# A change to a kernel

A Trainium2 kernel in raw Bass. Each change is traced through the code before it is run; then its result is given, and at the end why.

## The inputs

From the reference program:

~~~python
D_MODEL = 1024
BATCH = 1
SEQ = 256
DEPTH = 2
N_MIXERS = 3
HEAD_DIM = 64
DIFF_HEADS = D_MODEL // (2 * HEAD_DIM)
ATTN_QBLOCK = 128
DIL_HEADS = D_MODEL // HEAD_DIM
DIL_PATTERNS = ((128, 1), (512, 4), (2048, 16))
DIL_QBLOCK = 64
RWKV_HEADS = D_MODEL // HEAD_DIM
DECAY_LORA = 64
AAA_LORA = 64
GATE_LORA = 128
MEM_LEN = 256
XATT_HEADS = 4
D_FF = 2816
CONV_WIDTH = 3
ALPHA = (2 * DEPTH) ** 0.25
BETA = (8 * DEPTH) ** -0.25
LN_EPS = 1e-5
GN_EPS = 64e-5
NEG_INF = -1e30
N_A = len(range(0, DEPTH, N_MIXERS))
N_B = len(range(1, DEPTH, N_MIXERS))
N_C = len(range(2, DEPTH, N_MIXERS))
GRID_W = 64
CTX_LEN = 256
N_MIXERS_2 = 2
EPS = 1e-6
SSD_EXPAND = 2
D_INNER = SSD_EXPAND * D_MODEL
SSD_HEADDIM = 64
SSD_HEADS = D_INNER // SSD_HEADDIM
SSD_GROUPS = 8
SSD_HPG = SSD_HEADS // SSD_GROUPS
SSD_STATE = 128
SSD_CONV_K = 5
SSD_CHUNK = 64
SSD_GN = SSD_GROUPS * SSD_STATE
SSD_CONV_DIM = D_INNER + 2 * SSD_GN
SSD_PROJ_DIM = D_INNER + SSD_CONV_DIM + 2 * SSD_HEADS
def setup_inputs(seed=0):
    out = dict(first_inputs(seed))
    for name, value in second_inputs(seed + 1).items():
        if name != "x":
            out[name + "_2"] = value
    return out
def setup_inputs(seed=0):
    import zlib
    import numpy as np
    out = dict(_drawn_inputs(seed))
    spreads = {}
    factors = {'diff_lambda': 5.956, 'ssd_d_skip_2': 8.0}
    for name, (base, spread) in spreads.items():
        noise = np.random.default_rng([zlib.crc32(name.encode()), seed]).standard_normal(out[name].shape)
        drawn = base * np.exp(spread * noise) if base else spread * noise
        out[name] = jnp.asarray(drawn.astype(out[name].dtype))
    for name, factor in factors.items():
        out[name] = (out[name] * factor).astype(out[name].dtype)
    return out
~~~

## The kernel

This version passes the check below. Parts that the changes do not touch are left out, as marked.

~~~python
import math
from contextlib import ExitStack, contextmanager
import concourse.bass as bass
import numpy as np
from concourse import mybir
F32 = mybir.dt.float32
F32R = mybir.dt.float32r
I32 = mybir.dt.int32
ALU = mybir.AluOpType
ACT = mybir.ActivationFunctionType
AX = mybir.AxisListType
P = 128
D = 1024
T = 256
NT = T // P
KC = D // P
# ... lines 17 to 19 left out
FC = FF // P
# ... lines 21 to 81 left out
    ROW[_name] = slice(_at, _at + _n)
    _at += _n
NROW = _at
LNROWS = 14
MORE_SEMS = ["in_ctx", "in_wdt", "mod_ready", "n_ready", "abs_ready", "e_ready", "dA_ready",
# ... lines 87 to 93 stand in the diff
    def __init__(self, eng, sems):
        self.eng, self.sems = eng, sems
        self.n, self.local, self.per, self.i = {}, {}, None, None
    def now(self, key):
        base = self.n.get(key, 0)
        if self.per is None:
            return base
        step = self.per.get(key, 0)
        here = base + self.local.get(key, 0)
        return here + self.i * step if step else here
    def up(self, key, k=1):
        if self.per is None:
            self.n[key] = self.n.get(key, 0) + k
        else:
            assert key in self.per, f"{key} is not declared for this loop"
            self.local[key] = self.local.get(key, 0) + k
        return self.now(key)
    @contextmanager
    def rounds(self, count, per):
        with self.eng.Fori(0, count) as i:
            self.i, self.per, self.local = i, per, {}
            yield i
            assert self.local == per, (self.local, per)
        self.i, self.per = None, None
        for key, k in per.items():
            self.n[key] = self.n.get(key, 0) + k * count
    def took(self, name, k=1):
        return self.up(("took", name), k)
    def own(self, name):
        return self.up(("own", name))
    def filled(self, b):
        return self.up(("bank", b))
    def freed(self, b):
        return self.up(("freed", b))
def build(nc, slabs, x_in, xT_in, memT_in, ctx_in, pt_in, row_in, ln_in, wdt_in, out):
    with ExitStack() as ctx:
        def sb(name, shape, dt=F32):
            return ctx.enter_context(nc.sbuf_tensor(name, shape, dt))
# ... lines 132 to 135 left out
        S = {name: ctx.enter_context(nc.semaphore(name)) for name in SEMS}
        landed = [ctx.enter_context(nc.semaphore(f"slab_landed{s}")) for s in range(RING)]
        full = {r: [ctx.enter_context(nc.semaphore(f"full_{r}{b}")) for b in range(8)]
                for r in ("act", "dve")}
        free = {r: [ctx.enter_context(nc.semaphore(f"free_{r}{b}")) for b in range(8)]
                for r in ("act", "dve")}
        bank = [ctx.enter_context(nc.psum_tensor(f"bank{b}", [P, 512], F32)) for b in range(8)]
# ... lines 143 to 151 left out
        ident = sb("ident", [P, P])
# ... lines 153 to 160 left out
        small = sb("small", [P, 576])
# ... lines 162 to 165 left out
        arena = sb("arena", [P, 28672])
        def cut(at, *dims):
            n = int(np.prod(dims))
            assert at + n <= 28672, (at, dims)
            v = arena[:, at:at + n]
            if len(dims) == 2:
                return v.rearrange("p (a b) -> p a b", a=dims[0])
            if len(dims) == 3:
                return v.rearrange("p (a b c) -> p a b c", a=dims[0], b=dims[1])
            return v
        st_bn = small[:, 0:24].rearrange("p (t s c) -> p t s c", t=2, s=2)
        st_mv = small[:, 24:28].rearrange("p (t c) -> p t c", t=2)
        st_var = small[:, 28:30]
        st_rstd = small[:, 30:32]
        neg_half = small[:, 32:34]
        nlam = small[:, 34:35]
        lam2 = small[:, 35:39]
        mx = small[:, 40:56]
        nmx = small[:, 56:72]
        sm = small[:, 72:88]
        rs = small[:, 88:104]
# ... lines 187 to 193 stand in the diff
        epsb = small[:, 568:569]
        sub_col = small[:, 230:231]
        qscale = small[:, 184:192]
        tok_i = small[:, 192:200].bitcast(I32)
        tok_f = small[:, 200:206]
        sq = small[:, 206:210].rearrange("p (s t) -> p s t", s=2)
        var2 = small[:, 210:212]
        rstd2 = small[:, 212:214]
        dcol = small[:, 232:248]
# ... lines 203 to 213 left out
        xP = cut(2048, XH, 512)
        xPT = cut(14336, XH, 512)
        gqT = cut(0, 24, T)
        gkT = cut(6144, 24, T)
        gvN = cut(12288, NT, 3 * D)
# ... lines 219 to 225 stand in the diff
        xn = [cut(at, NT, D) for at in (8192, 12288, 4096, 12288)]
        def part(name, at, *dims):
            return nc.alloc_sbuf_tensor_at(name, [P, *dims], F32R, offset=at)
        w_lo = part("w_lo", ring_at, RING, SLAB)
        w_hi = part("w_hi", arena_at + 4 * 20480, RING, SLAB)
        x_hi = part("x_hi", arena_at + 4 * 18432, KC, T)
# ... lines 232 to 249 left out
        junk = [cut(at, D) for at in (10240, 11264, 12288)]
# ... lines 251 to 261 left out
        w_half = [part(f"w_half{at}", arena_at + 4 * at, KC, P)
                  for at in (12288, 13312, 18432, 19456, 20480, 21504)]
# ... lines 264 to 300 left out
        def modulation(v, L, layer):
            v.wait_ge(full["dve"][4], L.filled(4))
# ... lines 303 to 306 left out
            v.wait_ge(free["dve"][4], L.freed(4))
# ... lines 308 to 389 left out
        def more_vector(v, L, step, network, split_x, by_chunks, norm_stats, norm_scale):
# ... lines 391 to 407 left out
            def residual(n, after, bias=False, by_row=None):
                for b in (0, 1, 2, 3) if n == 0 else (0, 1):
                    v.wait_ge(free["act"][b], marks["gate"][n][b])
                if bias:
                    v.wait_ge(S["in_ln"], 16 * 7)
                for tt in range(NT):
                    for h in range(2):
                        b = 2 * tt + h
                        c = slice(h * 512, (h + 1) * 512)
                        v.wait_ge(full["dve"][b], L.filled(b))
                        t = dist[:, h, :]
                        if bias:
                            v.tensor_tensor(t, bank[b][:, :], bias_row[:, c], ALU.add) \
                                .then_inc(free["dve"][b], 1)
                            v.wait_ge(free["dve"][b], L.freed(b))
# ... lines 423 to 428 left out
                        elif by_row is not None:
# ... lines 430 to 433 left out
                            v.wait_ge(free["dve"][b], L.freed(b))
                        else:
                            v.tensor_tensor(t, bank[b][:, :], gate_row[:, c], ALU.mult) \
                                .then_inc(free["dve"][b], 1)
                            v.wait_ge(free["dve"][b], L.freed(b))
                        v.tensor_tensor(x[:, tt, c], x[:, tt, c], t, ALU.add) \
                            .then_inc(S["res_ready"], 1)
                        v.wait_ge(S["res_ready"], L.own("res_ready"))
# ... lines 442 to 460 left out
            for q in range(4):
                v.wait_ge(free["act"][4 + q], marks["ctxT"][4 + q])
# ... lines 463 to 479 left out
            for q in range(4):
                v.wait_ge(free["act"][4 + q], marks["latT"][4 + q])
# ... lines 482 to 493 left out
            def steps_of_time():
                u, m, z, z2, s, e = tmp
                v.wait_ge(full["dve"][7], L.filled(7))
# ... lines 497 to 499 left out
                v.wait_ge(free["dve"][7], L.freed(7))
# ... lines 501 to 521 left out
            def sums_of_time():
                v.wait_ge(full["dve"][5], L.filled(5))
                v.tensor_copy(cumN, bank[5][:, 0:256]).then_inc(free["dve"][5], 1)
                v.wait_ge(free["dve"][5], L.freed(5))
# ... lines 526 to 528 left out
                v.wait_ge(full["dve"][6], L.filled(6))
# ... lines 530 to 532 left out
                v.wait_ge(free["dve"][6], L.freed(6))
# ... lines 534 to 550 left out
            for j in range(24):
# ... lines 552 to 558 left out
                v.wait_ge(free["dve"][b], L.freed(b))
            for b in range(4, 8):
                v.wait_ge(free["act"][b], marks["xs"][b])
            def states(g):
                if g >= 4:
                    v.wait_ge(free["act"][4 + g % 4], marks["states"][4 + g % 4] + g // 4)
# ... lines 565 to 579 left out
            for j in range(4):
# ... lines 581 to 587 left out
                v.wait_ge(free["dve"][j], L.freed(j))
# ... lines 589 to 591 left out
            def inputs_of(g):
                v.wait_ge(full["dve"][6], L.filled(6))
# ... lines 594 to 602 left out
                v.wait_ge(free["dve"][6], L.freed(6))
            def masked_scores(g):
# ... lines 605 to 613 left out
                v.wait_ge(free["dve"][2], L.freed(2))
            def bounded(q):
                b = q % 2
                v.wait_ge(full["dve"][b], L.filled(b))
# ... lines 618 to 623 left out
            def head(q):
# ... lines 625 to 630 left out
                v.wait_ge(free["act"][q % 2], marks["heads_act"][q % 2] + q // 2 + 1)
# ... lines 632 to 634 left out
            def combine(g):
                b, y = 4 + g % 2, ring_y[g % 2]
                v.wait_ge(full["dve"][b], L.filled(b))
# ... lines 638 to 645 left out
                v.wait_ge(free["dve"][b], L.freed(b))
                zb = (3, 7)[g % 2]
                v.wait_ge(free["act"][zb], marks["heads_act"][zb] + g // 2 + 1)
                v.tensor_tensor(y, y, ring_z[g % 2], ALU.mult).then_inc(S["yz_ready"], 1)
                v.wait_ge(S["yz_ready"], L.own("yz_ready"))
            def split_y(g):
                v.wait_ge(S["y_hi"], L.took("y_hi"))
# ... lines 653 to 679 left out
            v.wait_ge(full["dve"][6], L.filled(6))
            v.tensor_scalar(sq[:, 0, :], bank[6][:, 0:NT], -2.0, None, ALU.mult) \
                .then_inc(free["dve"][6], 1)
            v.wait_ge(free["dve"][6], L.freed(6))
# ... lines 684 to 692 left out
            for j in range(KC):
                v.wait_ge(free["act"][j % 4], marks["pw1"][j % 4] + j // 4 + 1)
# ... lines 695 to 720 left out
            for tt in range(NT):
                for b in (4 + 2 * tt, 5 + 2 * tt):
                    v.wait_ge(free["act"][b], marks["vN"][b])
# ... lines 724 to 745 left out
        def context(a, L, copy_out, hi, at):
            if at == 3:
# ... lines 748 to 753 left out
                a.activation(wdt2[:, :, 0:64], wdt, ACT.Copy).then_inc(S["wdt_hi"], 1)
            if at == 8:
                a.wait_ge(S["mod_ready"], L.took("mod_ready"))
                for q in range(4):
                    a.wait_ge(full["act"][4 + q], L.filled(4 + q))
# ... lines 759 to 768 left out
        def more_scalar(a, L, copy_out, proj_T, proj_N, x_to_T, network, hi):
            def mod_out(dst, scale, bias, chunks=KC, func=ACT.Identity):
                for at in range(0, chunks, 8):
                    for q in range(4):
                        a.wait_ge(full["act"][4 + q], L.filled(4 + q))
# ... lines 774 to 808 left out
            for tt in range(NT):
                a.wait_ge(S["x_ready"], marks["x_ready"] + 2 * (tt + 1))
# ... lines 811 to 816 left out
            for j in range(24 + 2):
                if j == 1:
                    copy_out(7, dtT[:, T:2 * T], bank[7][:, 0:T])
                if j < 24:
                    a.wait_ge(full["act"][j % 4], L.filled(j % 4))
# ... lines 822 to 838 left out
                if j < 24:
                    a.wait_ge(free["dve"][j % 4], marks["conv"][j % 4] + j // 4 + 1)
# ... lines 841 to 844 left out
            for j in range(4):
                a.wait_ge(full["act"][j], L.filled(j))
# ... lines 847 to 853 left out
                a.wait_ge(free["dve"][j], marks["conv"][j] + 7)
# ... lines 855 to 859 left out
            def turned(g):
# ... lines 861 to 863 left out
                for c in range(2):
                    a.activation(yT_hi[:, 2 * g + c, :], ring_y[g % 2][:, c, :], ACT.Copy,
                                 scale=pt[:, snw + c:snw + c + 1]) \
                        .then_inc(S["y_hi" if c else "a_step"], 1)
            def across_scores(g):
                a.wait_ge(full["act"][2], L.filled(2))
# ... lines 870 to 872 left out
            def gate_of(g):
                zb = (3, 7)[g % 2]
                a.wait_ge(full["act"][zb], L.filled(zb))
# ... lines 876 to 920 left out
            def row_squares(n):
                for tt in range(NT):
                    for h in range(2):
                        c = slice(h * 512, (h + 1) * 512)
                        a.wait_ge(S["res_ready"], L.took("res_ready"))
# ... lines 926 to 940 left out
            a.wait_ge(S["hT_ready"], L.now("hidden"))
# ... lines 942 to 947 left out
            for j in range(KC):
                if j + 2 < KC:
                    hi("pw1", j + 2)
                a.wait_ge(full["act"][j % 4], L.filled(j % 4))
# ... lines 952 to 975 left out
        def more_tensor(pe, L, free_of, frees, fill, slab, begun, col_T, col_T_split, col_N, rows,
                        rows_split, tokens_to_T, project, for_rounds, mark, split_pairs):
            def to_T(src, chunks=KC, between=None):
                for at in range(0, chunks, 8):
                    for b_ in (4, 5, 6, 7):
                        pe.wait_ge(free_of(b_), frees(b_))
# ... lines 982 to 994 left out
            def gate(layer, part):
                for b_ in (0, 1):
                    pe.wait_ge(free_of(b_), frees(b_))
# ... lines 998 to 1037 left out
            def turn(src, tt):
                if tt == 0:
                    for b_ in (4, 5, 6, 7):
                        pe.wait_ge(free_of(b_), frees(b_))
# ... lines 1042 to 1066 left out
            for b_ in (0, 1, 2, 3):
                pe.wait_ge(free_of(b_), frees(b_))
            marks["conv"] = mark("dve")
            for j in range(24 + 2):
# ... lines 1071 to 1086 left out
                if j == 6:
                    pe.wait_ge(S["dA_ready"], L.took("dA_ready"))
                    pe.wait_ge(S["consts"], L.took("consts", 4))
                    for b_ in (5, 6):
                        pe.wait_ge(free_of(b_), frees(b_))
                    for n, (stream, masks) in enumerate([(2, (0, 1)), (0, (3, 2))]):
                        for tt in range(NT):
                            for d, mk in enumerate(masks):
                                at = n * 128 + tt * 64 + 32 * d
# ... lines 1096 to 1135 left out
            for b_ in (0, 1, 2, 3, 4, 5, 6, 7):
                pe.wait_ge(free_of(b_), frees(b_))
# ... lines 1138 to 1148 left out
            def gate_part(g, j):
                zb, ch = (3, 7)[g % 2], j // 2
# ... lines 1151 to 1210 left out
            for b_ in (0, 1, 2, 3):
                pe.wait_ge(free_of(b_), frees(b_))
# ... lines 1213 to 1288 left out
            for b_ in (4, 5, 6, 7):
                pe.wait_ge(free_of(b_), frees(b_))
# ... lines 1291 to 1295 left out
        marks = {}
# ... lines 1297 to 1304 left out
        def _(pe):
            L = Ledger(pe, S)
            last = {}
            def free_of(b):
                return free[last.get(b, "act")][b]
            def frees(b):
                return L.now((last.get(b, "act"), b))
            def fill(ins, b, first, then=None):
                ins.then_inc(full[first][b], 1)
                last[b] = then or first
                L.up((last[b], b))
# ... lines 1316 to 1349 left out
            def col_T_half(stage, u, ch, b, src=(x_hi, x_lo), used_up=False, waits=None):
# ... lines 1351 to 1359 left out
                for k in range(KC):
                    if waits and ch == 0 and k in waits:
# ... lines 1362 to 1371 left out
            def col_T_split(stage, u, b, src=(x_hi, x_lo), used_up=False, waits=None):
                for ch in range(2):
                    col_T_half(stage, u, ch, b, src, used_up, waits)
# ... lines 1375 to 1393 left out
            def rows_split(stage, src=(h_hi, h_lo), n_slabs=FC // 2, ready=("hT_ready", 2), hook=None):
                for b_ in (0, 1, 2, 3):
                    pe.wait_ge(free_of(b_), frees(b_))
                def tile(j, tt, ks, hs, begins):
                    s = (FIRST[stage] + j) % RING
                    wh = w_hi[:, s, :].rearrange("p (k c) -> p k c", k=2)
                    wl = w_lo[:, s, :].rearrange("p (k c) -> p k c", k=2)
                    t = slice(tt * P, (tt + 1) * P)
                    for k in ks:
                        sh, sl = src[0][:, 2 * j + k, t], src[1][:, 2 * j + k, t]
                        first, end = j == 0 and k == 0, j == n_slabs - 1 and k == 1
                        for n, (st, w) in enumerate([(sh, wh), (sh, wl), (sl, wh)]):
                            for h in hs:
                                ins = pe.matmul(bank[2 * tt + h][:, :], st,
                                                w[:, k, h * 512:(h + 1) * 512],
                                                start=(first and n == 0), stop=(end and n == 2))
                                begun(ins, begins and k == ks[0] and n == 0 and h == hs[0])
                                if end and n == 2:
                                    fill(ins, 2 * tt + h, "dve")
                def ready_for(j):
                    if hook:
                        hook(j)
                    if ready == "bank":
                        pe.wait_ge(free_of(4 + j), frees(4 + j))
                    elif ready:
                        pe.wait_ge(S[ready[0]], L.took(*ready))
                    pair(stage, j)
                last_two = (n_slabs - 2, n_slabs - 1)
                for j in range(n_slabs - 2):
                    ready_for(j)
                    for k in range(2):
                        for tt in range(NT):
                            tile(j, tt, (k,), (0, 1), k == 0 and tt == 0)
                for j in last_two:
                    ready_for(j)
                    tile(j, 0, (0, 1), (0, 1), j == last_two[0])
                tile(last_two[0], 1, (0, 1), (0, 1), False)
                for h in range(2):
                    tile(last_two[1], 1, (0, 1), (h,), h == 0)
            def rows(stage, n, src):
                for b_ in (0, 1, 2, 3):
                    pe.wait_ge(free_of(b_), frees(b_))
# ... lines 1436 to 1492 left out
            def cross(layer):
                project_split("T", f"xq{layer}", turned_x())
                for b_ in (0, 1, 2, 3):
                    pe.wait_ge(free_of(b_), frees(b_))
                for h in range(XH):
                    b = 4 + h
                    pe.wait_ge(free_of(b), frees(b))
                    for tt in range(NT):
                        for c in range(2):
                            ins = pe.matmul(bank[b][:, tt * T:(tt + 1) * T],
                                            qT[:, 2 * h + c, tt * P:(tt + 1) * P],
                                            xkT[layer][:, 2 * h + c, :], start=(c == 0), stop=(c == 1))
                    ins.then_inc(full["dve"][b], 1)
                for h in range(XH):
                    pe.wait_ge(S["a_ready"], L.took("a_ready"))
                    for mt in range(NT):
                        for tt in range(NT):
                            ins = pe.transpose(bank[h][:, mt * T + tt * P:mt * T + (tt + 1) * P],
                                               xP[:, h, tt * T + mt * P:tt * T + (mt + 1) * P],
                                               ident[:, :])
# ... lines 1513 to 1522 left out
                rows_split(f"xwo{layer}", (x_hi, x_lo), 4, "bank")
            def turn_ctx(j):
                if j == 4:
                    for b in (4, 5, 6, 7):
                        pe.wait_ge(free_of(b), frees(b))
                    pe.wait_ge(S["n_ready"], L.took("n_ready", NT))
                    for q in range(4):
                        for c in range(2):
                            for tt in range(NT):
                                k = 2 * q + c
                                ins = pe.transpose(
                                    bank[4 + q][:, c * T + tt * P:c * T + (tt + 1) * P],
                                    ctxN[:, tt, k * P:(k + 1) * P], ident[:, :])
                        fill(ins, 4 + q, "act")
                    marks["ctxT"] = {b: L.now(("act", b)) for b in range(8)}
            def ada(stage, u, r, i=0, last_one=False):
                w = slab(stage, u, i).rearrange("p (k c) -> p k c", k=KC)
                b = 5 + r % 2
                pe.wait_ge(free_of(b), frees(b))
                for k in range(KC):
                    q = 32 * (k % 4)
# ... lines 1544 to 1559 stand in the diff
                    pe.wait_ge(S["sc_ready"], L.took("sc_ready"))
# ... lines 1561 to 1586 stand in the diff
            pe.wait_ge(free_of(4), frees(4))
            fill(pe.transpose(bank[4][:, 0:P], row[:, ROW["subln"]], ident[:, :]), 4, "dve")
            project_split("T", "dk")
            project_split("N", "dv")
            for b_ in (0, 1, 2, 3):
                pe.wait_ge(free_of(b_), frees(b_))
            marks["pv"] = L.now(("act", 2))
            pe.wait_ge(S["mem_split"], L.took("mem_split"))
            def turn_head(g):
# ... lines 1596 to 1600 left out
                for tt in range(NT):
                    ins = pe.transpose(bank[4 + g % 4][:, tt * P:(tt + 1) * P],
                                       oN[:, tt, g * P:(g + 1) * P], ident[:, :])
                ins.then_inc(full["act"][4 + g % 4], 1)
            for h in range(DIFF_HEADS + 3):
# ... lines 1606 to 1617 left out
                if h >= 3:
                    g = h - 3
                    for b_ in (g % 2, 2):
                        pe.wait_ge(free_of(b_), frees(b_))
# ... lines 1622 to 1650 left out
            turned = turned_x()
# ... lines 1652 to 1655 left out
            for b_ in (0, 1, 2, 3):
                pe.wait_ge(free_of(b_), frees(b_))
# ... lines 1658 to 1672 left out
            for q in range(pairs + 3):
# ... lines 1674 to 1689 left out
                if q >= 3:
# ... lines 1691 to 1697 left out
                    at = 0
# ... lines 1699 to 1711 left out
            for b_ in (6, 7):
                pe.wait_ge(free_of(b_), frees(b_))
# ... lines 1714 to 1724 left out
        def _(pool):
# ... lines 1726 to 1741 left out
            pool.memset(ident[:, :], 0.0).then_inc(S["g_step"], 1)
# ... lines 1743 to 1778 left out
            def los(stage, first, slabs_per):
                at = lambda n: n * slabs_per + slabs_per - 1
# ... lines 1781 to 1790 left out
            def rstd_of_head(g):
                pool.wait_ge(S["var_o"], g + 1)
                pool.tensor_tensor(rs16[:, 2 * g:2 * g + 2], ss16[:, 2 * g:2 * g + 2],
                                   half16[:, 0:2], ALU.pow).then_inc(S["rstd_o"], 1)
# ... lines 1795 to 1846 left out
        def _(v):
# ... lines 1848 to 1851 left out
            def norm_stats(tt, rows):
                for h in range(2):
                    part = x[:, tt, h * 512:(h + 1) * 512]
                    v.wait_ge(full["dve"][2 * tt + h], L.filled(2 * tt + h))
# ... lines 1856 to 1858 left out
                    v.wait_ge(free["dve"][2 * tt + h], L.freed(2 * tt + h))
# ... lines 1860 to 1886 left out
            def cross():
                for h in range(XH):
                    v.wait_ge(full["dve"][4 + h], L.filled(4 + h))
                    s = bank[4 + h][:, :].rearrange("p (t k) -> p t k", t=NT)
                    m = slice(2 * h, 2 * h + 2)
                    step(v.tensor_reduce(mx[:, m], s, AX.X, ALU.max))
# ... lines 1893 to 1908 left out
            def gated(i, u, conv):
                b = u
                v.wait_ge(free["act"][b], L.up(("raw", b)))
                gate, val = raw[:, u, 0:T], raw[:, u, T:2 * T]
                j = i * 4 + u
                if conv is not None:
                    w = lambda t: pt_col(PT[f"cw{conv}"].start + t * FC, j)
                    p = pre[:, u, :]
                    step(v.tensor_scalar(p, gate, w(1), pt_col(PT[f"cb{conv}"].start, j), ALU.mult,
# ... lines 1918 to 1920 left out
                    v.scalar_tensor_tensor(out=p[:, 0:T - 1], in0=gate[:, 1:T], scalar=w(2),
                                           in1=p[:, 0:T - 1], op0=ALU.mult, op1=ALU.add) \
                                               .then_inc(S["pre_ready"], 1)
                    v.wait_ge(S["pre_ready"], L.own("pre_ready"))
                v.wait_ge(S["act_ready"], L.took("act_ready"))
                step(v.tensor_tensor(act[:, u, :], act[:, u, :], val, ALU.mult))
                step(v.tensor_copy(h_hi[:, j, :], act[:, u, :]))
# ... lines 1928 to 1933 stand in the diff
            def split_mem():
                v.wait_ge(S["in_mem"], 16)
                step(v.tensor_copy(m_hi[:, :, :], sideT))
                v.tensor_tensor(m_lo[:, :, :], sideT, m_hi[:, :, :].bitcast(F32), ALU.subtract) \
                    .then_inc(S["mem_split"], 1)
                v.wait_ge(S["mem_split"], L.own("mem_split"))
            def split_x(stage, pieces):
                for b, p in pieces:
                    if stage == "dq":
                        v.wait_ge(S["in_xT"], 16)
                    else:
                        v.wait_ge(free["act"][b], marks["x" + stage][b])
                    step(v.tensor_copy(x_hi[p], xT[p]))
                    v.tensor_tensor(x_lo[p], xT[p], x_hi[p].bitcast(F32), ALU.subtract) \
                        .then_inc(S["x_split"], 1)
                    v.wait_ge(S["x_split"], L.own("x_split"))
            def split_turned(by_class=False):
                for tt in range(NT):
                    for q in range(2):
# ... lines 1953 to 1960 left out
                        v.wait_ge(S["x_hi"], L.took("x_hi"))
                        v.tensor_tensor(part(x_lo), src, part(x_hi).bitcast(F32), ALU.subtract) \
                            .then_inc(free["dve"][b], 1)
                        v.wait_ge(free["dve"][b], L.freed(b))
            def split_o():
                for h in range(XH):
                    v.wait_ge(S["o_hi"], L.took("o_hi"))
                    ck = slice(2 * h, 2 * h + 2)
                    v.tensor_tensor(x_lo[:, ck, :], bank[4 + h][:, :].rearrange("p (c t) -> p c t", c=2),
                                    x_hi[:, ck, :].bitcast(F32), ALU.subtract) \
                        .then_inc(free["dve"][4 + h], 1)
                    v.wait_ge(free["dve"][4 + h], L.freed(4 + h))
            by_chunks = [(4 + q, (slice(0, P), slice(2 * q, 2 * q + 2), slice(0, T)))
                         for q in range(4)]
            def network(stage, conv=None):
                if conv is None:
                    split_x(stage, by_chunks)
                else:
                    split_turned()
                L.n.update({("raw", b): marks[stage][b] for b in range(4)})
                one = {("own", "hT_ready"): 1, ("took", "act_ready"): 1, ("own", "v_step"): 2}
# ... lines 1982 to 1992 stand in the diff
            step(v.tensor_scalar(tmpN[:, 0, 0:512], diff_i, -float(T), None, ALU.add))
            step(v.tensor_scalar(tmpN[:, 0, 512:1024], tmpN[:, 0, 0:512], -1.0, None, ALU.mult))
            step(v.tensor_tensor(tmpN[:, 0, 0:512], tmpN[:, 0, 0:512], tmpN[:, 0, 512:1024], ALU.max))
            step(v.tensor_scalar(dist0[:, :], tmpN[:, 0, 0:512], -8.0, None, ALU.mult))
            step(v.tensor_scalar(tok_i[:, 2:4], tok_i[:, 0:2], 15, 4, ALU.bitwise_and,
# ... lines 1998 to 2028 left out
            step(v.tensor_tensor(lp, lr[:, :, 0, :], lr[:, :, 1, :], ALU.mult))
            v.tensor_reduce(lam2[:, 0:2], lp, AX.X, ALU.add).then_inc(S["lam_ready"], 1)
            v.wait_ge(S["lam_ready"], L.own("lam_ready"))
            v.wait_ge(S["exp_ready"], L.took("exp_ready"))
# ... lines 2033 to 2039 stand in the diff
            v.tensor_scalar(sub_col, bank[4][:, 0:1], 1.0 - LAMBDA_INIT, None, ALU.mult) \
                .then_inc(free["dve"][4], 1)
            v.wait_ge(free["dve"][4], L.freed(4))
            for h in range(DIFF_HEADS + 6):
                if h < DIFF_HEADS:
                    slope = 2.0 ** (-8.0 * (h + 1) / DIFF_HEADS)
                    base = 4 * (h % 4)
                    for c in range(2):
                        b = 4 + 2 * (h % 2) + c
                        v.wait_ge(full["dve"][b], L.filled(b))
# ... lines 2050 to 2059 left out
                        v.wait_ge(free["dve"][b], L.freed(b))
# ... lines 2061 to 2082 left out
                if 0 <= h - 4 < DIFF_HEADS:
                    g = h - 4
                    v.wait_ge(free["act"][2], marks["pv"] + g + 1)
# ... lines 2086 to 2091 left out
                    v.tensor_scalar(ss16[:, 2 * g:2 * g + 2], ss16[:, 2 * g:2 * g + 2], LN_EPS, None,
                                    ALU.add).then_inc(S["var_o"], 1)
                    v.wait_ge(S["var_o"], L.own("var_o"))
                if 0 <= h - 5 < DIFF_HEADS:
                    g = h - 5
                    v.wait_ge(S["rstd_o"], g + 1)
# ... lines 2098 to 2105 left out
                if h > DIFF_HEADS:
                    for g in {9: (0, 1), 10: (2, 3), 11: (4, 5), 12: (6,), 13: (7,)}[h]:
                        v.wait_ge(S["o_hi"], L.took("o_hi"))
# ... lines 2109 to 2124 left out
            for q in range(DIL_HEADS // 2 + 1):
                if q < DIL_HEADS // 2:
                    for hh in range(2):
                        slope = 2.0 ** (-8.0 * (2 * q + hh + 1) / DIL_HEADS)
                        i = 4 * (q % 2) + 2 * hh
                        for tt in range(NT):
                            b = 2 * hh + tt
                            v.wait_ge(full["dve"][b], L.filled(b))
# ... lines 2133 to 2137 left out
                            v.wait_ge(free["dve"][b], L.freed(b))
# ... lines 2139 to 2164 left out
        def _(a):
            L = Ledger(a, S)
            def copy_out(b, dst, src=None, **kw):
                a.wait_ge(full["act"][b], L.filled(b))
                a.activation(dst, bank[b][:, :] if src is None else src,
                             ACT.Copy if not kw else ACT.Identity, **kw).then_inc(free["act"][b], 1)
                L.freed(b)
# ... lines 2172 to 2184 left out
            def x_to_T(by_class=False):
                for tt in range(NT):
                    for q in range(2):
                        b, ck = 4 + 2 * tt + q, slice(4 * q, 4 * q + 4)
                        a.wait_ge(full["act"][b], L.filled(b))
# ... lines 2190 to 2198 left out
                        ins.then_inc(S["x_hi"], 1)
            def proj_scaled(dst, stage):
                for u in range(4):
                    ahead_of(stage, u)
                    a.wait_ge(full["act"][u], L.filled(u))
# ... lines 2204 to 2211 left out
            def hi(stage, u, i=0):
                g = FIRST[stage] + u
                a.wait_ge(landed[g % RING], 16 * (g // RING + 1) + i * 16)
                for h in range(2):
                    c = slice(h * SLAB // 2, (h + 1) * SLAB // 2)
                    a.activation(w_hi[:, g % RING, c], ring[:, g % RING, c], ACT.Copy) \
                        .then_inc(S["hi_ready"], 1)
            def while_norm(kind, stage, dst, then):
                def out(u, b):
                    if kind == "T":
                        copy_out(b, dst[:, 2 * u:2 * u + 2, :])
                    else:
                        copy_out(b, dst[:, :, 256 * u:256 * (u + 1)],
# ... lines 2225 to 2233 left out
            def cross(layer):
                proj_T(qT, f"xq{layer}")
# ... lines 2236 to 2247 left out
                for h in range(XH):
                    copy_out(h, xPT[:, h, :])
                for h in range(XH):
                    a.wait_ge(full["act"][4 + h], L.filled(4 + h))
                    a.activation(x_hi[:, 2 * h:2 * h + 2, :],
                                 bank[4 + h][:, :].rearrange("p (c t) -> p c t", c=2), ACT.Copy) \
                        .then_inc(S["o_hi"], 1)
                hi(f"xwo{layer}", 2)
# ... lines 2256 to 2263 stand in the diff
                            hi(net, 2 * (n + 2) + 1, 2 * i)
                        elif n == FC - 1:
                            hi(out_, 0)
# ... lines 2267 to 2275 stand in the diff
                    if conv:
                        ahead(4 * i + u) if isinstance(i, int) else ahead(u, i)
                        a.wait_ge(S["pre_ready"], L.took("pre_ready"))
                        src = pre[:, u, :]
                    else:
# ... lines 2281 to 2290 stand in the diff
                        one(i, u)
                for u in range(2):
# ... lines 2293 to 2299 stand in the diff
                    hi(out_, j)
                L.up("hidden", FC)
            hi("dq", 0)
            hi("dq", 1)
            for u in range(4):
                ahead_of("dq", u)
                a.wait_ge(full["act"][u], L.filled(u))
                for c in range(2):
                    ins = a.activation(qT[:, 2 * u + c, :], bank[u][:, c * T:(c + 1) * T], ACT.Copy,
                                       scale=2.0 ** (2 * u + c + 1))
                    ins.then_inc(free["act"][u] if c else S["a_step"], 1)
                L.freed(u)
# ... lines 2312 to 2319 left out
            def turned_head(g):
                a.wait_ge(full["act"][4 + g % 4], L.filled(4 + g % 4))
                a.activation(x_hi[:, g, :], bank[4 + g % 4][:, 0:T], ACT.Copy, scale=sub_col) \
                    .then_inc(S["o_hi"], 1)
            for h in range(DIFF_HEADS + 3):
# ... lines 2325 to 2333 left out
                if h >= 3:
                    g = h - 3
                    a.wait_ge(full["act"][2], L.filled(2))
# ... lines 2337 to 2399 left out
def kernel(**inputs):
# ... lines 2401 to 2403 left out
    def cols(w, *starts):
        w = w.reshape(KC, P, w.shape[1] // P, P)
        pick = [c for s in starts for c in s]
# ... lines 2407 to 2414 left out
    def with_ada(w, ada):
        net, ada = gated(w), cols(ada, span(0, 6 * D))
# ... lines 2417 to 2420 left out
    for layer in range(2):
# ... lines 2422 to 2470 left out
~~~

## The check

Each version is built for the chip and then run in the instruction-level simulator with its race detector on. The run must end, and the outputs must be finite and agree with the reference within bounds. A version can fail by a data race, a semaphore race, a deadlock, NaN or inf, wrong values, a read of memory that it has not written, or a refusal by the build. The simulator fills memory that was never written with NaN and refuses most reads of bytes that still belong to an earlier tile. The race detector takes semaphore waits and drains, with what follows from them, as order. Queue order serves between TensorE's matmuls and transposes, except in the row-tile case below; on another engine it does not order a compute instruction's write after an earlier compute instruction's read, whatever the distance. It also counts as data races, when nothing orders them, two engines on one PSUM bank and 32-partition quadrant, reads included; two matmuls from different row tiles of one tiling mode into one bank and quadrant; and two Pool instructions in which different Q7 cores both read or both write the same 16 partitions, the cores being counted from each operand's start partition. A wait on an engine's compute instruction covers its earlier compute instructions. Most reads of SBUF or PSUM bytes last written under another tensor's name are refused, padding included.

## Change 1, to the kernel above

~~~diff
--- before.py
+++ after.py
@@ -87,7 +87,7 @@
              "cum_ready", "ean_ready", "cact_ready", "conv_done", "xw_ready", "dec_ready",
              "m_ready", "m_used", "v_ready", "row_used", "out_ready", "qscale_ready",
              "sq_ready", "wdt_hi", "wdt_ready", "c_split", "pre0_ready", "dt_ready", "yz_ready",
-             "y_hi", "o_hi", "var_o", "rstd_o", "x_hi", "res_ready",
+             "y_hi", "o_hi", "var_o", "rstd_o", "x_hi", "res_ready", "ada_kept",
              "ea_ready", "g_off", "h0_used", "y_split", "yy_ready", "ssq_ready",
              "min_ready"]
 class Ledger:
@@ -187,7 +187,7 @@
         ss16 = small[:, 104:120]
         rs16 = small[:, 120:136]
         half16 = small[:, 136:152]
-        pick = small[:, 152:154]
+        pick = small[:, 264:296]
         modA = small[:, 168:184]
         lamp = small[:, 312:440]
         dtn = small[:, 312:568].rearrange("p (t h) -> p t h", t=4)
@@ -219,7 +219,8 @@
         gS = cut(18432, 6, 1024)
         gPT = cut(24576, 4, 1024)
         goT = tri[:, :, :, :].rearrange("p a b c -> p (a b c)").rearrange("p (a b) -> p a b", a=8)
-        modR = cut(15360, 4, 256)
+        modR = cut(15360, 2, 256)
+        modC = cut(15872, 24, 16)
         raw = cut(11264, 4, 512)
         pre = cut(13312, 4, T)
         act = cut(14336, 4, T)
@@ -1544,16 +1545,15 @@
                     ins = pe.matmul(bank[b][q:q + 32, 0:256], sc_in[:, k, :], w[:, k, :],
                                     start=(k < 4), stop=(k >= 4))
                     begun(ins, k == 0 and last_one)
-                fill(ins, b, "act")
-            def ada_T(j, r):
-                pe.wait_ge(free_of(5 + r % 2), frees(5 + r % 2))
-                for ch in range(2):
-                    at = 2 * (2 * j + ch)
-                    dst = bank[4][:, at:at + 2] if isinstance(j, int) \
-                        else bank[4][:, 0:96][:, bass.ds(at, 2)]
-                    ins = pe.matmul(dst, modR[:, r, ch * P:(ch + 1) * P], pick, start=True,
-                                    stop=True)
-                return ins
+                fill(ins, b, "dve")
+            def ada_columns(layer):
+                pe.wait_ge(free_of(4), frees(4))
+                pe.wait_ge(S["ada_kept"], 24 * (layer + 1))
+                kept = modC.rearrange("p u (c q s) -> p q (u c) s", c=2, q=4)
+                for q in range(4):
+                    ins = pe.matmul(bank[4][32 * q:32 * (q + 1), 0:96].rearrange("p (a s) -> p a s", s=2),
+                                    pick, kept[:, q, :, :], start=True, stop=True)
+                fill(ins, 4, "dve")
             def network(layer):
                 stage = f"f{layer}"
                 if layer == 0:
@@ -1561,26 +1561,27 @@
                     pe.wait_ge(S["pick_ready"], L.took("pick_ready"))
                 for_rounds("act")
                 marks[stage] = {q: L.now(("act", q)) for q in range(8)}
+                marks[f"ada{layer}"] = {b: L.now(("dve", b)) for b in (5, 6)}
                 turned = turned_x()
-                pe.wait_ge(free_of(4), frees(4))
                 for b_ in (5, 6):
                     pe.wait_ge(free_of(b_), frees(b_))
-                    last[b_] = "act"
-                per = {("act", q): 2 if q > 4 else 1 for q in (0, 1, 2, 3, 5, 6)}
+                    last[b_] = "dve"
+                per = {("act", q): 1 for q in range(4)} | {("dve", q): 2 for q in (5, 6)}
                 with L.rounds(5, per | {("took", "lo_ready"): 8}) as i:
                     for u in range(4):
                         ada(stage, 2 * u, u, 2 * i)
                         col_T_split(stage, 2 * u + 1, u, waits=turned if u == 0 else None)
-                        ada_T(i * 4 + u, u)
                 for u in range(2):
                     ada(stage, 2 * u, u, 10)
                     col_T_split(stage, 2 * u + 41, u)
-                    ada_T(20 + u, u)
                 ada(stage, 4, 2, 10)
                 ada(stage, 5, 3, 10, last_one=True)
-                ada_T(22, 2)
-                fill(ada_T(23, 3), 4, "dve")
-                rows_split(f"fo{layer}", hook=turn_ctx if layer else None)
+                def between(j):
+                    if j == 2:
+                        ada_columns(layer)
+                    if layer:
+                        turn_ctx(j)
+                rows_split(f"fo{layer}", hook=between)
             pe.wait_ge(S["consts"], L.took("consts"))
             project_split("T", "dq", split_pairs())
             pe.wait_ge(S["in_row"], 16)
@@ -1928,6 +1929,11 @@
                 v.tensor_tensor(h_lo[:, j, :], act[:, u, :], h_hi[:, j, :].bitcast(F32),
                                 ALU.subtract).then_inc(S["hT_ready"], 1)
                 v.wait_ge(S["hT_ready"], L.own("hT_ready"))
+            def turn_ada(u):
+                b = 5 + u % 2
+                v.wait_ge(full["dve"][b], L.filled(b))
+                v.transpose(modR[:, u % 2, :], bank[b][:, 0:256]).then_inc(free["dve"][b], 1)
+                v.wait_ge(free["dve"][b], L.freed(b))
             def pt_col(start, j):
                 return pt[:, start + j:start + j + 1] if isinstance(j, int) \
                     else pt[:, start:start + FC][:, bass.ds(j, 1)]
@@ -1982,11 +1988,21 @@
                 if conv is not None:
                     one |= {("own", "v_step"): 4, ("own", "pre_ready"): 1}
                 per = {k: 4 * n for k, n in one.items()} | {("raw", b): 1 for b in range(4)}
+                if conv is not None:
+                    per |= {(k, b): 2 for k in ("bank", "freed") for b in (5, 6)}
                 with L.rounds(5, per) as i:
                     for u in range(4):
+                        if conv is not None:
+                            turn_ada(u)
                         gated(i, u, conv)
                 for u in range(2):
+                    if conv is not None:
+                        turn_ada(u)
                     gated(5, u, conv)
+                if conv is not None:
+                    turn_ada(2)
+                    v.wait_ge(S["ada_kept"], 24 * conv + 22)
+                    turn_ada(3)
             split_x("dq", by_chunks)
             split_mem()
             v.wait_ge(S["iota"], L.took("iota", 3))
@@ -2033,7 +2049,7 @@
             step(v.tensor_tensor(lam2[:, 0:1], lam2[:, 3:4], lam2[:, 2:3], ALU.subtract))
             step(v.tensor_scalar(nlam, lam2[:, 0:1], -LAMBDA_INIT, None, ALU.add))
             v.wait_ge(S["consts"], L.took("consts"))
-            v.tensor_reduce(pick, ident.rearrange("p (q c) -> p c q", q=4)[:, 0:2, :], AX.X,
+            v.tensor_reduce(pick, ident.rearrange("p (q c) -> p c q", q=4), AX.X,
                             ALU.add).then_inc(S["pick_ready"], 1)
             v.wait_ge(S["pick_ready"], L.own("pick_ready"))
             v.wait_ge(full["dve"][4], L.filled(4))
@@ -2256,8 +2272,12 @@
                 hi(f"xwo{layer}", 3)
             def network(func, conv, layer):
                 net, out_ = (f"f{layer}", f"fo{layer}") if conv else (f"h{layer}", f"ho{layer}")
-                def ada_out(u):
-                    copy_out(5 + u % 2, modR[:, u, :], bank[5 + u % 2][:, 0:256])
+                def ada_out(u, j):
+                    b = 5 + u % 2
+                    a.wait_ge(free["dve"][b], L.up(("turned", b)))
+                    a.activation(modC[:, j, :].rearrange("p (c s) -> p c s", s=2),
+                                 modR[:, u % 2, :].rearrange("p (c s) -> p c s", s=32)[:, :, 0:2],
+                                 ACT.Copy).then_inc(S["ada_kept"], 1)
                 def ahead(n, i=0):
                     if conv:
                         if n < FC - 2:
@@ -2267,9 +2287,7 @@
                     else:
                         hi(net, n + 2, i) if n < FC - 2 else hi(out_, n + 2 - FC)
                 def one(i, u):
-                    if conv:
-                        ada_out(u)
-                    else:
+                    if not conv:
                         ahead(4 * i + u) if isinstance(i, int) else ahead(u, i)
                         a.wait_ge(S["hT_ready"], L.n["hidden"] + (i * 4 + (u + 1 - 4)))
                     copy_out(u, raw[:, u, :])
@@ -2281,10 +2299,13 @@
                         a.wait_ge(free["act"][u], L.now(("freed", u)))
                         src = raw[:, u, 0:T]
                     a.activation(act[:, u, :], src, func).then_inc(S["act_ready"], 1)
+                    if conv:
+                        ada_out(u, i * 4 + u)
                 per = {("bank", b): 1 for b in range(4)} | {("freed", b): 1 for b in range(4)}
                 if conv:
-                    per |= {("took", "pre_ready"): 4} | {(k, b): 2 for k in ("bank", "freed") for b in (5, 6)}
+                    per |= {("took", "pre_ready"): 4, ("turned", 5): 2, ("turned", 6): 2}
                 if conv:
+                    L.n.update({("turned", b): marks[f"ada{layer}"][b] for b in (5, 6)})
                     hi(net, 3)
                 with L.rounds(5, per) as i:
                     for u in range(4):
@@ -2293,7 +2314,7 @@
                     one(5, u)
                 if conv:
                     for u in (2, 3):
-                        ada_out(u)
+                        ada_out(u, 20 + u)
                 for j in range(1 if conv else 2, 11):
                     if conv and layer == 1:
                         context(a, L, copy_out, hi, j)
~~~

### Trace

1. The hunks, in order.
- `MORE_SEMS`: adds "ada_kept".
- `pick`: grows from 2 to 32 columns and moves to `small[:, 264:296]`.
- `modR`: shrinks to two slots, arena 15360..15872. The new `modC` is 24x16 at 15872..16256.
- PE `ada`: fills banks 5/6 for "dve". `ada_T` gives way to `ada_columns`, four matmuls into bank 4.
- PE `network`: adds `marks["ada{layer}"]`, sets `last[5/6]` to "dve", changes `per`, and calls `ada_columns` from the hook at j == 2.
- VectorE: `turn_ada` transposes bank 5/6 into `modR[:, u % 2]`. There are new ledger keys, and a tail of turns 2 and 3 around a wait on `ada_kept`.
- `pick`'s reduce covers all 32 columns.
- ScalarE: `ada_out` copies `modR` to `modC`, counts "turned", and runs after the activation.

2. Values. `ada` leaves partial sums at partition 32q+s, column n. The Trainium skill's VectorE page says its transpose works in independent 32x32 blocks, so `modR[32q+i, 32c+s]` holds row s, column 32c+i. `[:, :, 0:2]` keeps s = 0, 1, giving 8x2 = 16 values, which match `modC[:, j, :]`. In `ada_columns`, `pick[p, m]` is 1 where p % 32 == m, so each matmul sums the four partials and puts column 128c+32q+m at partition 32q+m, free position 2(2u+c)+s. The old `at = 2 * (2 * j + ch)` gives the same place. `(u c)` merges, since strides 16 and 8 with c=2 are uniform. Values agree.

3. Matmul legality: K=128, M=32, N=96 fp32, with outputs starting at partitions 0/32/64/96 of one bank. Each `start=True` clears only its own quadrant, and all four use one row tile. The VectorE transpose takes one PSUM input and writes fp32 to SBUF. The shapes are sound.

4. `pick` at 264..296: the printed neighbours are `dcol` 232..248 and `dtn`/`lamp` from 312. Lines 203 to 213 are left out, so other names there are not visible. `pick_ready` orders its first read.

5. Could any byte of `modC` be unwritten? Loop indices i*4+u cover 0..19, `one(5, u)` covers 20 and 21, and `ada_out(u, 20 + u)` covers 22 and 23. PE waits for `24 * (layer + 1)` increments, so all rows are present.

6. Ledger assertions. VectorE makes 2 turns per bank per round, and declares 2 for `bank` and `freed`. ScalarE counts "turned" 2 per bank. PE fills banks 5/6 twice each and banks 0..3 once. All three match `per`.

7. Reuse of `modR` by VectorE in the loop. Turn (i,2) overwrites slot 0, read by `ada_out` of u=0. Between them `gated(i, 1)` waits `act_ready` of u=1, an ScalarE instruction issued after `ada_out(0)`, and a wait covers earlier ones. The same holds across the round edge. In the tail, turn 2 follows `gated(5, 1)`, which covers j=20. Turn 3 waits for 22 increments, which includes j=21. Write-after-read is closed.

8. Does `ada_out` read only after the transpose? It waits `free["dve"][b]` for `L.up(("turned", b))`, based on `marks["ada{layer}"]`. For trips with `one`, `pre_ready` also covers it: VectorE finishes `turn_ada(u)` and its wait before `gated` issues `pre_ready`. For j=22 and 23 there is no `pre_ready`, so the count alone must be right.

9. Is that base right? It is taken as `L.now(("dve", b))` for banks 5 and 6 before `turned = turned_x()`. The same network's VectorE part begins with `split_turned()`, which ends on `.then_inc(free["dve"][b], 1)` and `L.freed(b)`; ScalarE's `x_to_T` names these banks `4 + 2 * tt + q`, so 4..7. The transposes feeding them need a PE fill with "act" first and "dve" then, which raises `("dve", 5)` and `("dve", 6)` by one. The bodies of `turned_x` and `tokens_to_T` are left out. In `cross` the sole visible preparation of the turned operand is the call `turned_x()` itself, and in `network` free waits on banks 4, 5 and 6 stood right behind it. Both suit a `turned_x` that issues the fills, though no printed line settles it.

10. Numbers with base B, if it issues them. After `split_turned`, `free["dve"][5]` is B+1. After ten loop turns it is B+11, after tail turn u=0 it is B+12, and after turn 2 it is B+13. ScalarE's `ada_out(2, 22)` waits for B+10+1+1 = B+12, already met by turn 0. Then it may read `modR` slot 0 while turn 2 writes it. Likewise `ada_out(3, 23)` asks for the value turn 1 reached. If the fills precede the mark, the base is exact and both reads are ordered.

11. Other orders. `ada_columns` waits bank 4's last reader and 24 `ada_kept`, and nothing ScalarE or VectorE does up to there needs rows_split slab 2, so no cycle forms. In layer 1 the fill at j=2 precedes `turn_ctx` at j=4, as `modulation` needs. Layer 1's `modR` writes follow `modulation`'s wait on PE, which follows the last `ada_out`. Earlier `xPT` bytes were read by PE before the fill VectorE waits on.

12. Weighing: data flow, capacity, ledger declarations and slot reuse close. The one exposed place is the "turned" base taken ahead of `turned_x()`. If that call fills banks 5 and 6, the two tail copies race with their transposes, on every layer. That reading is the likelier one from the printed uses, so a data race is forecast, with real doubt because the deciding body is left out.

Verdict before the run: it fails with a data race (chance of passing: 42 in 100).

### Result

The version passed the check.

## Why change 1 passed

A near version failed with a data race:

~~~text
RaceCondition: Single-core race (core 0)
WRITE(arena) without proper synchronization with prior op READ(arena) which is Activation instruction #306, but this WRITE is only synchronized with Activation instructions through #305.
Prior Instruction I-15645 : ACT Activation wait:S[free_dve6]>=18 out=[dt.float32@arena_set+16208:[[28672, 128], [1, 16]]] in=[dt.float32@arena_set+15616:[[28672, 128], [32, 8], [1, 2]], 0, 1, 0] func=ActivationFunctionType.Copy  update:S[ada_kept]++1
Current Instruction I-12737 : DVE StreamTranspose wait:S[full_dve6]>=17 out=[dt.float32@arena_set+15616:[[28672, 128], [1, 256]]] in=[dt.float32@bank6_set:[[512, 128], [1, 256]]]  update:S[free_dve6]++1
~~~

From that version to this one:

~~~diff
--- before.py
+++ after.py
@@ -2002,4 +2002,5 @@
                 if conv is not None:
                     turn_ada(2)
+                    v.wait_ge(S["ada_kept"], 24 * conv + 22)
                     turn_ada(3)
             split_x("dq", by_chunks)
~~~

The easiest break is the two-slot `modR`: `turn_ada` writes `modR[:, u % 2, :]` while ScalarE's `ada_out` may still read that slot. The rule, from the check, is that a write needs a wait covering the earlier read on another engine, and a wait on an engine's compute instruction covers that instruction and its earlier compute instructions, not that engine's later ones.

In the loop each `gated` waits for `act_ready`. The next unit's activation is queued after the previous `ada_out`, so its signal covers that read before the slot returns. Turn 2 is covered the same way: `gated(5, 1)` takes u=1's signal, queued after the copy for j=20. The copy for j=21 is queued after that signal, and no `gated` separates it from turn 3. `v.wait_ge(S["ada_kept"], 24 * conv + 22)` covers it.

The near version lacked only that line. Its message names the pair. The Activation output 16208 is 15872 + 21·16, so j=21; 15616 is slot 1. The transpose waits `full_dve6>=17` and is synchronized only through Activation #305, while the reader is #306.

The "turned" base must also count every earlier release. The reader's `free_dve6>=18` is a base of 7 plus 11 turns. The pass makes an exact base likely; the printed lines do not sum it fully.

On a chip. No chip run of this version is shown, and a pass in the simulator leaves that open.

The trace in hindsight. Step 9 went wrong, and steps 10 and 12 followed it. It took `turned = turned_x()` as issuing the transposes that fill banks 5 and 6, so that `marks[f"ada{layer}"]` came one release too early. That was inferred from the call's place and from the free waits after it.

The printed use points the other way. The result is passed as `waits=turned`, and `col_T_half` tests `if waits and ch == 0 and k in waits`, so the call yields waits keyed by chunk. `more_tensor` transposes in a function of its own, `turn(src, tt)`, and is handed `tokens_to_T`; the bodies of `turned_x` and `tokens_to_T` are left out, so this use is only a hint, and it is the passing run that tells against the guess. With fills made before the mark, `L.now(("dve", b))` already includes the release by `split_turned`, which is the exact base step 10 allowed as its other branch. A base one too low would have let the copies for j=22 and j=23 run beside their transposes; the passing run reports no such race.

Step 7 was right: it found the tail hazard of turn 3 and the line that closes it, yet step 12 weighed it below the guess.

To carry over. When a two-slot buffer is written and read by different engines in a software loop, check the tail separately: list which later signal covers the last read of each slot once the per-trip handshake stops. Before calling a counter base stale, check from its printed uses whether the call after the mark produces or only waits.
